# A change to a kernel

A Trainium2 kernel in raw Bass. Each change is traced through the code before it is run; then its result is given, and at the end why.

## The inputs

From the reference program:

~~~python
D_MODEL = 1024
BATCH = 1
SEQ = 512
DEPTH = 2
N_META = 16
EPS = 1e-6
A_HEADS = 4
A_WIDTH = D_MODEL
A_HEAD_DIM = A_WIDTH // A_HEADS
A_CHUNK = 64
B_WIDTH = D_MODEL
B_BLOCKS = 8
B_BLOCK_DIM = B_WIDTH // B_BLOCKS
B_CONV = 4
LRU_C = 8.0
C_HEADS = D_MODEL // 128
C_QK_DIM = D_MODEL // (2 * C_HEADS)
C_V_DIM = 2 * C_QK_DIM
ROT_DIM = C_QK_DIM // 4
ROPE_THETA = 500000.0
Q_BLOCK = 128
D_FF = 4 * D_MODEL
N_AB = (DEPTH + 1) // 2
N_C = DEPTH // 2
AB_SPLITS = [A_WIDTH, A_WIDTH, A_WIDTH, A_WIDTH, A_HEADS, A_HEADS, B_WIDTH, B_WIDTH]
AB_IN = sum(AB_SPLITS)
C_SPLITS = [C_HEADS * 2 * C_QK_DIM, C_HEADS * 2 * C_QK_DIM, C_HEADS * C_V_DIM]
C_IN = sum(C_SPLITS)
HEAD_DIM = 64
N_EVEN = (DEPTH + 1) // 2
N_ODD = DEPTH // 2
NORM_EPS = 1e-6
D_FF_2 = ((8 * D_MODEL // 3 + 255) // 256) * 256
POOL_WINDOWS = (2, 4, 8, 16)
POOL_GROUPS = len(POOL_WINDOWS)
POOL_WIDTH = D_MODEL // 4
POOL_GC = POOL_WIDTH // POOL_GROUPS
ATTN_Q_HEADS = (3 * D_MODEL // 4) // HEAD_DIM
def setup_inputs(seed=0):
    out = dict(first_inputs(seed))
    for name, value in second_inputs(seed + 1).items():
        if name != "x":
            out[name + "_2"] = value
    return out
def setup_inputs(seed=0):
    import zlib
    import numpy as np
    out = dict(_drawn_inputs(seed))
    spreads = {}
    factors = {'lru_b_r': 64.0,
     'lru_b_i': 52.262,
     'ev_sink_2': 8.0,
     'cv_dw_b_2': 6.577,
     'cv_ln_g_2': 4.577,
     'cv_ln_b_2': 26.56,
     'ssm_conv_b_2': 3.775,
     'ssm_D_2': 10.31,
     'ssm_norm_w_2': 5.222}
    for name, (base, spread) in spreads.items():
        noise = np.random.default_rng([zlib.crc32(name.encode()), seed]).standard_normal(out[name].shape)
        drawn = base * np.exp(spread * noise) if base else spread * noise
        out[name] = jnp.asarray(drawn.astype(out[name].dtype))
    for name, factor in factors.items():
        out[name] = (out[name] * factor).astype(out[name].dtype)
    return out
~~~

## The kernel

This version passes the check below. Parts that the changes do not touch are left out, as marked.

~~~python
import math
from contextlib import ExitStack
import numpy as np
import concourse.bass as bass
from concourse import mybir
P = 128
D = 1024
DT = D // P
META = 16
SEQ = 512
T1 = META + SEQ
T2 = SEQ
A_HEADS, A_DIM = 4, 256
CONV1 = 4
LRU_C = 8.0
C_HEADS, C_QK, C_V = 8, 64, 128
# ... lines 17 to 22 left out
HD = 64
# ... lines 24 to 30 left out
CHUNKS = {}
def _plan():
# ... lines 33 to 35 left out
        CHUNKS[name] = n
# ... lines 37 to 48 left out
    def ffn(i):
# ... lines 50 to 84 left out
def build(nc, xT, weights, vecs, mats, lru_w, pool_w, rope1, rope2, pool_inv, out):
    f32, f32r = mybir.dt.float32, mybir.dt.float32r
    ALU, ACT, AX = mybir.AluOpType, mybir.ActivationFunctionType, mybir.AxisListType
    tt, stt, ts = nc.vector.tensor_tensor, nc.vector.scalar_tensor_tensor, nc.vector.tensor_scalar
    mm = nc.tensor.matmul
    ctx = ExitStack()
    with ctx:
# ... lines 92 to 97 left out
        YH, YL = sb("y_hi", [P, DT, T1], f32r), sb("y_lo", [P, DT, T1], f32r)
        RAW = sb("w_raw", [P, 4, DT * P])
        WH, WL = sb("w_hi", [P, 2, DT * P], f32r), sb("w_lo", [P, 2, DT * P], f32r)
        ident = sb("ident", [P, P])
# ... lines 102 to 109 left out
        SM = sb("small", [P, 64])
        ident_b, mask_b = sb("ident_bf16", [P, P], mybir.dt.bfloat16), sb("mask_bf16", [P, P], mybir.dt.bfloat16)
        C_SUM = sb("c_sums", [P, 34])
        COL = sb("columns", [P, 144])
        RS, ACC = sb("scale", [P, T1]), sb("square_sum", [P, T1])
        AR = sb("arena", [P, 35 * T1])
        def area(at, tiles, width=T1):
            return AR[:, at * T1:at * T1 + tiles * width].rearrange("p (f t) -> p f t", t=width)
        G = ctx.enter_context(nc.psum_tensor("psum", [P, 8, 512], f32))
        GF = G[:, :, :].rearrange("p b n -> p (b n)")
        SCR = area(29, 6)
        SQ = [SCR[:, i, :] for i in range(2)]
        VAR, DEV = SCR[:, 4, 0:T2], SCR[:, 5, 0:T2]
        HSQ = [area(i, 1)[:, 0, :] for i in (26, 27, 28, 33)]
        VCOL, SCOL, RCOL = (COL[:, 8 * i:8 * i + 8] for i in range(3))
        HVAR, HDEV, HCOL = (COL[:, 24 + 40 * i:64 + 40 * i] for i in range(3))
# ... lines 126 to 141 left out
        h_ready, h_high, h_low = sem("h_ready"), sem("h_high"), sem("h_low")
        silu_done = sem("silu_done")
        ones_ready = sem("ones_ready")
        out_done = sem("out_done")
        st = {k: sem(k) for k in (
            "lru_w", "lru_sp", "lru_xc", "lru_ps", "lru_sg", "lru_ex", "lru_v", "lru_sq", "lru_h", "lru_ge",
# ... lines 148 to 154 stand in the diff
            "o_fe", "o_gp", "o_gt", "o_gu", "o_dg", "o_w", "o_m", "o_y", "o_yd", "o_z", "o_g", "o_gc", "o_mu", "o_xm", "o_sl")}
        block = ctx.enter_context(nc.Block())
        def is1(n):
            return n < CHUNKS["c_out"]
        def slots(n):
            return 2 if is1(n) else 4
# ... lines 161 to 202 left out
        def split_high(act, n, i, c):
# ... lines 204 to 206 left out
            nc.scalar.activation(WH[:, (n + c) % 2, :], RAW[:, (n + c) % 4, :], ACT.Copy).then_inc(high_ready, 1)
        def pool_stream(pool, begin, end):
            def one(n, i, c):
                pool.wait_ge(high_ready, 4 * i + n + c + 1)
                nc.gpsimd.tensor_tensor(WL[:, (n + c) % 2, :], RAW[:, (n + c) % 4, :], WH[:, (n + c) % 2, :],
                                        ALU.subtract).then_inc(low_ready, 1)
            fours(pool, end - begin, lambda i, c: one(begin, i, c))
        def product(pe, n, count, hi, lo, kt=8, start=0, follow=False, parts=None):
            w = width(n)
            if start >= count:
                return
            if not start and not follow and parts is None:
                pe.wait_ge(psum_free, n + 4)
            def step(i, c, waits=False):
                pe.wait_ge(low_ready, 4 * i + n + c + 1)
                pe.wait_ge(psum_free, 4 * i + n + c - slots(n) + 1 + 4)
                o = acc(n, c)
                banks = o.shape[1]
                ws = (n + c) % 2
                last = None
                for k in range(kt):
                    if waits:
                        pe.wait_ge(h_low, parts + k + 1)
                    for p, (wt, x) in enumerate(((WH, hi), (WH, lo), (WL, hi))):
                        for a in range(banks):
                            last = mm(o[:, a, :], wt[:, ws, k * P:k * P + P],
                                      x[:, k, a * (w // banks):(a + 1) * (w // banks)],
                                      start=(k == 0 and p == 0), stop=(k == kt - 1 and p == 2))
                last.then_inc(tile_done, 1)
            if parts is not None:
                step(0, 0, True)
                start = 1
            fours(pe, count, step, start=start)
# ... lines 240 to 260 left out
        def take_scaled_add(dve, n, count, dst, w):
            def step(i, c):
# ... lines 263 to 265 left out
                tt(toks(t, n), acc(n, c), toks(RS[:, 0:w], n), ALU.mult).then_inc(psum_free, 1)
# ... lines 267 to 269 left out
        def norm_act(act, name, srcs, w, beside=None):
            q, base, size = NORMS[name]
            for f, src in enumerate(srcs):
                if base + f >= 2:
                    act.wait_ge(sum_in, base + f - 1)
                nc.scalar.activation(SCR[:, (base + f) % 2, 0:w], src, ACT.Square).then_inc(sq_in, 1)
# ... lines 276 to 278 left out
            nc.scalar.activation(SCR[:, 5, 0:w], SCR[:, 4, 0:w], ACT.Sqrt).then_inc(std_in, 1)
# ... lines 280 to 290 left out
        def norm_dve_stats(dve, name, w, dims):
# ... lines 292 to 296 left out
            nc.vector.reciprocal(SCR[:, 4, 0:w], SCR[:, 5, 0:w])
            dve.drain()
        def split_act(act, name, his, w, start=0):
            for f, hi in enumerate(his, start):
                tmp = SCR[:, 2 + f % 2, 0:w]
                act.wait_ge(h_ready, READY_AT[name] + f + 1)
                nc.scalar.activation(hi, tmp, ACT.Copy).then_inc(h_high, 1)
        def norm_split_dve(dve, srcs, gains, his, los, w, base):
            n = len(srcs)
            def make(f):
                stt(SCR[:, 2 + f % 2, 0:w], srcs[f], gains[f], SCR[:, 4, 0:w], ALU.mult,
# ... lines 308 to 311 left out
            for f in range(n):
                dve.wait_ge(h_high, base + f + 1)
                if f < 2:
                    dve.drain()
                tt(los[f], SCR[:, 2 + f % 2, 0:w], his[f], ALU.subtract).then_inc(h_low, 1)
# ... lines 317 to 320 left out
        SPLIT_AT, READY_AT = {}, {}
        order = [("lru", 8), ("mh", 8)]
        order += [(f"mlp0_{p}", f) for p, f in enumerate(FF1_PARTS)] + [("ch", 8)]
        order += [(f"mlp1_{p}", f) for p, f in enumerate(FF1_PARTS)]
        def ffn_order(i):
            return [(f"ffn{i}_{p}", f) for p, f in enumerate(FF2_PARTS)]
        order += ffn_order(0) + [("e_pool", 2), ("e_attn", 6)] + ffn_order(1) + ffn_order(2)
        order += [("o_g", 4), ("ssm", 8)] + ffn_order(3)
        at = ready = 0
        for name, size in order:
# ... lines 331 to 337 stand in the diff
        SCALES = ["mix0", "mlp0", "mix1", "mlp1"]
        PREPS = ["mix0", "mlp0", "mix1", "mlp1", "f0", "even", "f1", "f2", "odd", "f3"]
        PREP_GAIN = {"mix0": ("norm_mix", 0), "mlp0": ("norm_mlp", 0), "mix1": ("norm_mix", 1), "mlp1": ("norm_mlp", 1),
                     "f0": ("norm_w_2", 0), "even": ("norm_w_2", 2), "f1": ("norm_w_2", 4), "f2": ("norm_w_2", 6),
                     "odd": ("norm_w_2", 8), "f3": ("norm_w_2", 10)}
        SUMS = ["mix0", "mlp0", "mix1", "mlp1", "final", "f0p", "evenp", "f1p", "f2p", "oddp", "f3p"]
        SQUARES = {}
# ... lines 345 to 347 left out
        def resid(block2):
            return [H[:, f, META:T1] if block2 else H[:, f, :] for f in range(DT)]
# ... lines 350 to 356 left out
        def square(act, name, f, src, w):
            dst = ACC if f == 0 else SQ[f % 2]
            nc.scalar.activation(dst[:, 0:w], src, ACT.Square).then_inc(squared, 1)
# ... lines 360 to 364 left out
        def parts_of(name):
            return (YH, YL) if name == "mix0" else (XH, XL)
        def high_part(act, name, f, w):
            r = resid(not wide(name))[f]
            nc.scalar.activation(parts_of(name)[0][:, f, 0:w], r, ACT.Copy, scale=prep_gain(name, f)).then_inc(x_high, 1)
        def low_part(dve, name, f, w):
# ... lines 371 to 373 left out
            stt(lo[:, f, 0:w], r, prep_gain(name, f), hi[:, f, 0:w], ALU.mult, ALU.subtract).then_inc(x_low, 1)
# ... lines 375 to 389 left out
        def root_act(act, name, w):
            act.wait_ge(mean_ready, SUMS.index(name) + 1)
            n = len(token_tiles(w))
            nc.scalar.activation(SCOL[:, 0:n], VCOL[:, 0:n], ACT.Sqrt).then_inc(dev_ready, 1)
        def root_dve(dve, name, w, scale=1.0):
# ... lines 395 to 399 left out
            nc.vector.reciprocal(RCOL[:, 0:n], SCOL[:, 0:n]).then_inc(root_ready, 1)
        def scale_act(act, name, w, func):
            act.wait_ge(spread, SUMS.index(name) + 1)
            nc.scalar.activation(RS[:, 0:w], GF[:, 3072:3072 + w], func).then_inc(scale_ready, 1)
        WIDE_SUMS = ["f0", "even", "f1", "f2", "odd", "f3"]
        def first_tiles(pe, name, n, more=None):
# ... lines 406 to 410 left out
            def passes(c, k):
                o = acc(n, c)
                parts = o.shape[1]
# ... lines 414 to 431 left out
            else:
                for k in range(DT):
# ... lines 434 to 437 left out
                    src = ACC if k == 0 else SQ[k % 2]
                    mm(G[:, 4, :], ones[:, :], src[:, 0:T2], start=(k == 0), stop=(k == DT - 1)).then_inc(wide_summed, 1)
        def first_act(act, name, n, func=ACT.Copy):
# ... lines 441 to 444 left out
            else:
                split_high(act, n + 2, 0, 0)
                act.wait_ge(wide_mean, WIDE_SUMS.index(name) + 1)
                nc.scalar.activation(DEV, VAR, ACT.Sqrt).then_inc(wide_dev, 1)
# ... lines 449 to 469 left out
        def tail_dve(dve, n, name, w, finish, low):
# ... lines 471 to 475 left out
            for f in range(DT):
# ... lines 477 to 479 left out
                dve.sem_inc(psum_free, 1)
# ... lines 481 to 502 left out
        def post_dve(dve, name, g, scale, y=None):
# ... lines 504 to 506 left out
            if name == "final":
                for f in range(DT + 2):
                    if f < DT:
                        stt(r[f], r[f], g[f], ps, ALU.mult, ALU.mult).then_inc(updated, 1)
                    if f >= 2:
                        low_part(dve, AFTER[name], f - 2, T2)
            else:
                y = YF if y is None else y
                def term(f):
                    stt(SCR[:, 2 + f % 2, 0:T2], y[:, f, 0:T2], g[f], ps, ALU.mult, ALU.mult).then_inc(term_ready, 1)
# ... lines 517 to 530 left out
        def heads_pe(pe, heads, size, base, bc, w, beside=None):
            tiles = token_tiles(w)
            nt = len(tiles)
            if beside:
                beside(0)
            for h in range(heads):
                pe.wait_ge(hn_sq, base + size * (h + 1))
                for j, (t0, _, _) in enumerate(tiles):
                    for e in range(size):
                        last = mm(G[:, 4, nt * h + j:nt * h + j + 1], HSQ[(size * h + e) % 4][:, t0:t0 + P], ones[:, 0:1],
                                  start=(e == 0), stop=(e == size - 1))
                last.then_inc(hn_sum, 1)
            if beside:
                beside(1)
            pe.wait_ge(hn_rec, 1 if base == 0 else 2)
            for h in range(heads):
                if beside and h == heads // 2:
                    beside(2)
                if h >= 2:
                    pe.wait_ge(hn_used, bc + h - 1)
                for j, (t0, t1, m) in enumerate(tiles):
                    last = mm(GF[:, HB[h % 2] + t1:HB[h % 2] + t1 + m],
                              HCOL[:, nt * h + j:nt * h + j + 1].broadcast_to([P, P]), ident[:, t1 - t0:t1 - t0 + m],
                              start=True, stop=True)
                last.then_inc(hn_bc, 1)
            if beside:
                beside(3)
        HB = (2048, 3072)
        def heads_act(act, name, src, heads, size, base, bc, hi, w, beside=None):
            cols = len(token_tiles(w)) * heads
            for i in range(heads * size):
                if i >= 4:
                    act.wait_ge(hn_sum, bc + (i - 4) // size + 1)
                nc.scalar.activation(HSQ[i % 4][:, 0:w], src[:, i, 0:w], ACT.Square).then_inc(hn_sq, 1)
            if beside:
                beside(1)
            act.wait_ge(hn_var, 1 if base == 0 else 2)
            nc.scalar.activation(HDEV[:, 0:cols], HVAR[:, 0:cols], ACT.Sqrt).then_inc(hn_dev, 1)
            if not beside:
                split_act(act, name, [hi[:, i, 0:w] for i in range(heads * size)], w)
                return
            n = heads * size
            for k in range(2):
                beside(2 + k)
                split_act(act, name, [hi[:, i, 0:w] for i in range(k * n // 2, (k + 1) * n // 2)], w, k * n // 2)
            beside(4)
        def heads_dve(dve, name, src, heads, size, dims, g, base, bc, hi, lo, w, beside=None, floor=None):
            cols = len(token_tiles(w)) * heads
            if beside:
                beside(0)
            dve.wait_ge(hn_sum, bc + heads)
            if floor is None:
                ts(HVAR[:, 0:cols], G[:, 4, 0:cols], 1.0 / dims, EPS, ALU.mult, ALU.add).then_inc(hn_var, 1)
            else:
                stt(HVAR[:, 0:cols], G[:, 4, 0:cols], 1.0 / dims, floor, ALU.mult, ALU.add).then_inc(hn_var, 1)
            dve.wait_ge(hn_dev, 1 if base == 0 else 2)
            nc.vector.reciprocal(HCOL[:, 0:cols], HDEV[:, 0:cols]).then_inc(hn_rec, 1)
            n = heads * size
            if beside:
                beside(1)
            def make(i):
                h = i // size
                if i % size == 0:
                    dve.wait_ge(hn_bc, bc + h + 1)
                last = stt(SCR[:, 2 + i % 2, 0:w], src[:, i, 0:w], g[i], GF[:, HB[h % 2]:HB[h % 2] + w],
                           ALU.mult, ALU.mult).then_inc(h_ready, 1)
            make(0)
            for i in range(n):
                dve.drain()
                half = beside and i + 1 == n // 2
                if i + 1 < n and not half:
                    make(i + 1)
                dve.wait_ge(h_high, SPLIT_AT[name][0] + i + 1)
                last = tt(lo[:, i, 0:w], SCR[:, 2 + i % 2, 0:w], hi[:, i, 0:w], ALU.subtract).then_inc(h_low, 1)
                if (i + 1) % size == 0:
                    dve.drain()
                    dve.sem_inc(hn_used, 1)
                if half:
                    beside(2)
                    make(i + 1)
            if beside:
                beside(3)
            dve.drain()
# ... lines 614 to 619 left out
        def mlp_act(act, l):
            w = width(CHUNKS[f"mlp{l}_up0"])
            first_act(act, f"mlp{l}", CHUNKS[f"mlp{l}_up0"], ACT.Square)
            for p, f in enumerate(FF1_PARTS):
                n = CHUNKS[f"mlp{l}_up{p}"]
                def hidden(i, c):
                    act.wait_ge(psum_free, 4 * i + n + c + 1 + 4)
                    nc.scalar.activation(YH[:, 4 * i + c, 0:w], SCR[:, 2 + c % 2, 0:w], ACT.Square).then_inc(h_high, 1)
# ... lines 628 to 638 left out
        def mlp_dve(dve, l):
# ... lines 640 to 642 left out
            for p, f in enumerate(FF1_PARTS):
                n, s = CHUNKS[f"mlp{l}_up{p}"], SPLIT_AT[f"mlp{l}_{p}"][0]
                def step(i, c):
# ... lines 646 to 651 left out
                    dve.wait_ge(h_high, 4 * i + s + c + 1)
                    tt(YL[:, 4 * i + c, 0:w], SCR[:, c % 2, 0:w], YH[:, 4 * i + c, 0:w], ALU.subtract).then_inc(h_low, 1)
# ... lines 654 to 670 left out
        def ffn_act(act, i):
            first_act(act, f"f{i}", CHUNKS[f"ffn{i}_up0"])
            for p, f in enumerate(FF2_PARTS):
                n = CHUNKS[f"ffn{i}_up{p}"]
                def work(j, c):
# ... lines 676 to 679 left out
                    else:
                        nc.scalar.activation(YH[:, 2 * j + c // 2, 0:T2], SCR[:, c // 2, 0:T2],
                                             ACT.Copy).then_inc(h_high, 1)
# ... lines 683 to 692 left out
        def ffn_dve(dve, i):
            first_dve(dve, f"f{i}", CHUNKS[f"ffn{i}_up0"])
            for p, f in enumerate(FF2_PARTS):
                n, (s, _) = CHUNKS[f"ffn{i}_up{p}"], SPLIT_AT[f"ffn{i}_{p}"]
                u = i * sum(FF2_PARTS) + sum(FF2_PARTS[:p])
                def step(j, c):
# ... lines 699 to 701 left out
                    if c % 2 == 0:
                        tt(SCR[:, 2 + c // 2, 0:T2], acc(n, c)[:, 0, :], RS[:, 0:T2], ALU.mult).then_inc(psum_free, 1)
# ... lines 704 to 707 left out
                    dve.wait_ge(h_high, 2 * j + s + c // 2 + 1)
                    tt(YL[:, 2 * j + c // 2, 0:T2], SCR[:, c // 2, 0:T2], YH[:, 2 * j + c // 2, 0:T2],
                       ALU.subtract).then_inc(h_low, 1)
# ... lines 711 to 748 left out
        def lru_act(act):
            nc.scalar.activation(SM[:, 8:16], V[:, VEC["lam"]:VEC["lam"] + 8], ACT.Abs)
            act.drain()
            nc.scalar.activation(SM[:, 16:24], SM[:, 8:16], ACT.Exp, scale=-1.0).then_inc(st["lru_sp"], 1)
# ... lines 753 to 759 left out
            for f in range(DT):
# ... lines 761 to 770 left out
                nc.scalar.activation(TH, RG, ACT.Tanh, scale=DECAY[:, f:f + 1]).then_inc(st["lru_ex"], 1)
                split_high(act, CHUNKS["qk"] + 2, f // 2, 2 * (f % 2))
                act.wait_ge(st["lru_v"], f + 1)
                nc.scalar.activation(VV, UU, ACT.Sqrt, scale=-1.0).then_inc(st["lru_sq"], 1)
                act.wait_ge(h_ready, READY_AT["lru"] + f + 1)
                nc.scalar.activation(XH[:, f, :], SCR[:, 2 + f % 2, :], ACT.Copy).then_inc(h_high, 1)
# ... lines 777 to 792 left out
        def lru_dve(dve):
# ... lines 794 to 812 left out
            for f in range(DT):
# ... lines 814 to 816 left out
                stt(UU, UU, 1.0, TH, ALU.add, ALU.mult).then_inc(st["lru_v"], 1)
# ... lines 818 to 831 left out
                dve.wait_ge(h_high, SPLIT_AT["lru"][0] + f + 1)
                tt(XL[:, f, :], SCR[:, 2 + f % 2, :], XH[:, f, :], ALU.subtract).then_inc(h_low, 1)
                dve.drain()
                dve.sem_inc(st["lru_h"], 1)
                for c, dst in enumerate((MQ, MK)):
                    n = CHUNKS["qk"] + 2 * f + c
                    dve.wait_ge(tile_done, n + 1)
                    tt(toks(dst[:, f, :], n), acc(n, 0), toks(RS[:, :], n), ALU.mult).then_inc(psum_free, 1)
# ... lines 840 to 842 left out
        QA, KA, VF = area(0, 8), area(8, 8), area(26, 8)
        VT = AR[:, 16 * T1:16 * T1 + 4 * D].rearrange("p (j m) -> p j m", m=D)
        VT_META = AR[:, 24 * T1:24 * T1 + D]
# ... lines 846 to 856 left out
        def vt_act(act, done, copied, vt, rest):
            for f in range(DT):
# ... lines 859 to 862 left out
                nc.scalar.activation(rest[0:META, P * f:P * f + P], GF[0:META, bank + 512:bank + 640],
                                     ACT.Copy).then_inc(copied, 1)
# ... lines 865 to 871 left out
        def mlstm_pe(pe):
# ... lines 873 to 919 left out
            pe.wait_ge(st["ml_h"], A_HEADS)
# ... lines 921 to 924 left out
        def mlstm_act(act):
# ... lines 926 to 930 left out
            nc.scalar.activation(RE, RE, ACT.Exp, scale=-1.0).then_inc(st["ml_abs"], 1)
# ... lines 932 to 935 left out
            for h in range(A_HEADS):
# ... lines 937 to 940 left out
                nc.scalar.activation(EMB, GF[:, 1024:1024 + T1], ACT.Copy).then_inc(st["ml_bcc"], 1)
# ... lines 942 to 960 left out
        def mlstm_dve(dve):
            for s, row, bias in (("gi", GI, "i_bias"), ("gf", GX, "f_bias")):
# ... lines 963 to 965 left out
                ts(row, row, vec(bias, 0, A_HEADS), None, ALU.add).then_inc(psum_free, 1)
# ... lines 967 to 986 left out
            nc.vector.tensor_copy(ACOL[0:META, 16:20], GF[0:META, 2064:2068]).then_inc(st["ml_col"], 1)
            for h in range(A_HEADS):
                dve.wait_ge(st["ml_bcc"], h + 1)
                for j in range(N_TT):
                    s, r, c0 = N_TT * h + j, tail(j), P * j
                    dve.drain()
                    stt(DM[0:r, c0:c0 + r], NMB[0:r, c0:c0 + r], ACOL[0:r, 4 * j + h:4 * j + h + 1],
# ... lines 994 to 996 left out
                    stt((PM0, PM1)[s % 2][0:r, c0:T1], GF[0:r, c0:T1], A_DIM ** -0.5, DM[0:r, c0:T1],
# ... lines 998 to 1001 left out
                nc.vector.reciprocal(RC2, RC)
# ... lines 1003 to 1012 left out
            heads_dve(dve, "mh", MQ, A_HEADS, 2, A_DIM, gains("mlstm_norm", 0), 0, 0, YH, YL, T1,
# ... lines 1014 to 1017 left out
        ROT_W = [area(34, 1)[:, 0, :], ACC[:, :]]
        E0, E1 = ([area(26 + 2 * c + i, 1)[:, 0, :] for i in range(2)] for c in range(2))
        PT = AR[:, 30 * T1:30 * T1 + 4 * T2].rearrange("p (j m) -> p j m", m=T2)
        PT_META = AR[0:META, 30 * T1 + 4 * T2:30 * T1 + 5 * T2]
        LAM, GAIN_C, RSUM, SHARE = (SM[:, a:a + 1] for a in (40, 41, 42, 43))
        NEGM = [SM[:, 44 + 2 * i:46 + 2 * i] for i in range(2)]
        SUM0, SUM1 = C_SUM[:, 0:32], [C_SUM[:, 32 + i:33 + i] for i in range(2)]
# ... lines 1025 to 1030 stand in the diff
            return [first] if i < 3 else [first, first + 1]
        def unit_of_pair(use):
            return QT * (use // 5) + min(use % 5, 3)
        def score_parts(n, c):
            h, i = C_UNITS[n]
            w = META + P * (i + 1)
            uses = score_pairs(n)
# ... lines 1038 to 1041 left out
        def score_view(n, c):
            parts = score_parts(n, c)
            b, w = parts[0][0], parts[0][2]
            return G[:, b:b + len(parts), 0:w]
        def rot_pe(pe, f):
            src = (QA, KA)[f // DT]
# ... lines 1048 to 1050 left out
            for a in range(2):
                last = mm(G[:, 4 + a, 0:T1 // 2], rot1, src[:, f % DT, a * (T1 // 2):(a + 1) * (T1 // 2)],
                          start=True, stop=True)
            last.then_inc(st["c_rot"], 1)
        def rope_dve(dve, f):
            src = (QA, KA)[f // DT][:, f % DT, :]
            dve.drain()
            tt(ROT_W[0], src, ROPE[:, 0, :], ALU.mult)
# ... lines 1059 to 1061 left out
            tt(src, ROT_W[0], ROT_W[1], ALU.add).then_inc(st["c_rope"], 1)
        def values_pe(pe, f):
# ... lines 1064 to 1068 left out
            nc.tensor.transpose(G[0:META, O_BANK, 0:P], VF[:, f, 0:META], ident[:, :]).then_inc(st["c_vt"], 1)
        def values_act(act, f):
            act.wait_ge(st["c_vt"], f + 1)
            nc.scalar.activation(VT[:, :, P * f:P * f + P],
                                 G[:, T_BANK, :].rearrange("p (j m) -> p j m", m=P), ACT.Copy)
            nc.scalar.activation(VT_META[0:META, P * f:P * f + P], G[0:META, O_BANK, 0:P],
                                 ACT.Copy).then_inc(st["c_vc"], 1)
        def diff_pe(pe):
            first_tiles(pe, "mix1", CHUNKS["cq"])
            product(pe, CHUNKS["cq"], 8, XH, XL, start=2, follow=True)
            for f in range(DT):
                rot_pe(pe, f)
                product(pe, CHUNKS["ck"] + f, 1, XH, XL, follow=True)
            for f in range(DT):
                rot_pe(pe, DT + f)
                product(pe, CHUNKS["cv"] + f, 1, XH, XL, follow=True)
# ... lines 1085 to 1091 left out
            def scores(n):
                h, i = C_UNITS[n]
                t0 = META + P * i
                held = score_pairs(n)[-1] - 3
                if held >= 0:
                    pe.wait_ge(st["c_e"], unit_of_pair(held) + 1)
                for a in range(len(score_parts(n, 0))):
                    for c in range(2):
                        bank, k0, k1 = score_parts(n, c)[a]
                        rows = slice(C_QK * c, C_QK * c + C_QK)
                        mm(G[:, bank, 0:k1 - k0], QA[rows, h, t0:t0 + P], KA[rows, h, k0:k1], start=True, stop=k1 <= t0)
                for c in range(2):
# ... lines 1104 to 1141 stand in the diff
            act_idle(act, CHUNKS["ck"], 8)
            for f in range(DT):
                act_idle(act, CHUNKS["cv"] + f, 1)
                if f:
                    values_act(act, f - 1)
            values_act(act, DT - 1)
            act.wait_ge(st["c_lam"], 1)
            nc.scalar.activation(SM[:, 52:54], SM[:, 50:52], ACT.Exp).then_inc(st["c_lex"], 1)
            def exponents(n):
                act.wait_ge(st["c_mx"], n + 1)
                if n >= 2:
                    act.wait_ge(st["c_pt"], n - 1)
                w = META + P * (C_UNITS[n][1] + 1)
                for c, (e, total) in enumerate(((E0[n % 2], SUM0[:, n:n + 1]), (E1[n % 2], SUM1[n % 2]))):
                    s = score_view(n, c)
# ... lines 1157 to 1175 stand in the diff
            cl = V[:, VEC["c_lambda"]:VEC["c_lambda"] + 256].rearrange("p (a b m) -> p a b m", a=2, b=2)
            lp = SCR[:, 2, 0:128].rearrange("p (a m) -> p a m", a=2)
            tt(lp, cl[:, :, 0, :], cl[:, :, 1, :], ALU.mult)
            dve.drain()
            nc.vector.reduce_sum(SM[:, 50:52], lp, AX.X).then_inc(st["c_lam"], 1)
            nc.vector.tensor_copy(ident_b[:, :], ident[:, :])
            nc.vector.tensor_copy(mask_b[:, :], mask_le).then_inc(st["c_mask"], 1)
            n = CHUNKS["cq"]
            take(dve, n, 8, lambda ps, i, c: stt(toks(QA[:, 4 * i + c, :], n), ps, C_QK ** -0.5, toks(RS[:, :], n),
# ... lines 1185 to 1192 left out
            tt(LAM, SM[:, 53:54], SM[:, 52:53], ALU.subtract)
            dve.drain()
            ts(LAM, LAM, -LAMBDA_INIT, None, ALU.add)
            ts(GAIN_C, vec("subln"), 1.0 - LAMBDA_INIT, None, ALU.mult)
            def maxima(n):
                dve.wait_ge(st["c_s"], n + 1)
                h, i = C_UNITS[n]
                if i < 3:
                    bank = score_parts(n, 0)[0][0]
                    last = nc.vector.reduce_max(NEGM[n % 2], G[:, bank:bank + 2, 0:META + P * (i + 1)], AX.X, negate=True)
# ... lines 1203 to 1206 left out
            def head_out(h):
                dve.wait_ge(st["c_pv"], h + 1)
                nc.vector.tensor_copy(QA[:, h, 0:T2], G[:, O_BANK, :]).then_inc(st["c_o"], 1)
            maxima(0)
            for n, (h, i) in enumerate(C_UNITS):
                if n + 1 < len(C_UNITS):
# ... lines 1213 to 1215 left out
                w = META + P * (i + 1)
                dve.wait_ge(st["c_e"], n + 1)
                nc.vector.reciprocal(RSUM, SUM1[n % 2])
                dve.drain()
                stt(SHARE, RSUM, LAM, SUM0[:, n:n + 1], ALU.mult, ALU.mult)
                dve.drain()
                stt(E0[n % 2][:, 0:w], E1[n % 2][:, 0:w], SHARE, E0[n % 2][:, 0:w], ALU.mult,
                    ALU.add).then_inc(st["c_pd"], 1)
                if i == 0 and h:
                    head_out(h - 1)
            head_out(C_HEADS - 1)
            dve.drain()
            tt(SUM0, SUM0, SUM0, ALU.mult)
# ... lines 1229 to 1235 stand in the diff
        def final_act(act):
            post_act(act, "final")
        def final_dve(dve):
            post_dve(dve, "final", gains("norm_final", 0), 1.0)
        EU, EQ, EK, EV, KD = area(0, 2), area(2, 6), area(8, 2), area(10, 2), area(12, 4)
        EVT = AR[:, 16 * T1:16 * T1 + 4 * 256].rearrange("p (j m) -> p j m", m=256)
# ... lines 1242 to 1247 left out
        EMX, ENM, ESUM, ESK, ERS = (SM[:, a:a + 4] for a in (0, 4, 8, 12, 16))
# ... lines 1249 to 1252 left out
        def even_pe(pe):
            first_tiles(pe, "even", CHUNKS["eu"])
            for s, m in (("eq", 6), ("ek", 2), ("ev", 2)):
                product(pe, CHUNKS[s], m, XH, XL, follow=True)
            pe.wait_ge(psum_free, CHUNKS["e_out"] + 4)
            for f in range(2):
                last = None
                for j in range(NB):
                    last = nc.tensor.transpose(G[:, 4 + f, P * j:P * j + P], EV[:, f, P * j:P * j + P], ident[:, :])
                last.then_inc(st["e_vt"], 1)
            for f in range(10):
# ... lines 1264 to 1266 left out
                if f < 6:
                    last = mm(G[:, bank + 1, :], rot2, EQ[:, f, 0:T2], start=True, stop=True)
# ... lines 1269 to 1279 left out
            pe.wait_ge(h_low, split_end("e_pool"))
# ... lines 1281 to 1296 left out
            for h in range(Q_HEADS):
# ... lines 1298 to 1308 left out
                if h % 2 == 0 and h:
                    pe.wait_ge(h_low, SPLIT_AT["e_attn"][0] + h // 2)
# ... lines 1311 to 1317 left out
        def even_act(act):
# ... lines 1319 to 1323 left out
            for f in range(2):
                act.wait_ge(st["e_vt"], f + 1)
                nc.scalar.activation(EVT[:, :, P * f:P * f + P],
                                     G[:, 4 + f, :].rearrange("p (j m) -> p j m", m=P), ACT.Copy).then_inc(st["e_vc"], 1)
            split_act(act, "e_pool", [YH[:, f, 0:T2] for f in range(2)], T2)
            def pair_high(p):
                act.wait_ge(st["e_pv"], 2 * p + 2)
                nc.scalar.activation(YH[:, 2 + p, 0:T2], G[:, 7, :], ACT.Copy).then_inc(h_high, 1)
            for h in range(Q_HEADS):
# ... lines 1333 to 1335 left out
                for n in range(NB):
                    w = P * (band(n)[1] - band(n)[0] + 1)
                    nc.scalar.activation(EPM[:, n, 0:w], G[:, n, 0:w], ACT.Exp, bias=ENM[:, n:n + 1],
                                         scale=HD ** -0.5, accum_out=ESUM[:, n:n + 1])
# ... lines 1340 to 1345 left out
                nc.scalar.activation(EPT[:, :, :], GF[:, 2048:2048 + 10 * P].rearrange("p (j m) -> p j m", m=P),
                                     ACT.Copy).then_inc(st["e_ptc"], 1)
# ... lines 1348 to 1372 left out
        def even_dve(dve):
# ... lines 1374 to 1395 left out
            for f in range(2):
                dve.wait_ge(h_high, SPLIT_AT["e_pool"][0] + f + 1)
                tt(YL[:, f, 0:T2], SCR[:, 2 + f, 0:T2], YH[:, f, 0:T2], ALU.subtract).then_inc(h_low, 1)
            def pair_low(p):
                dve.wait_ge(h_high, SPLIT_AT["e_attn"][0] + p + 1)
                tt(YL[:, 2 + p, 0:T2], G[:, 7, :], YH[:, 2 + p, 0:T2], ALU.subtract).then_inc(h_low, 1)
# ... lines 1402 to 1507 left out
        def odd_act(act):
# ... lines 1509 to 1517 left out
            def step(i, c):
                split_high(act, CHUNKS["xbc"] + 2, i, c)
                if not (isinstance(i, int) and 4 * i + c == CONV_K // 2):
                    for e in range(2):
                        for f in range(2):
                            x, wj = tap(2 + f, 8 * i + 2 * c + 1 + e)
                            act.wait_ge(st["o_gu"], 16 * i + 4 * c + 2 * e + f + 1)
                            nc.scalar.activation(TAP[2 * e + f], x, ACT.Copy, scale=wj).then_inc(st["o_gt"], 1)
# ... lines 1526 to 1536 left out
            act.wait_ge(st["o_g"], 1)
# ... lines 1538 to 1540 left out
            for f in range(4):
                nc.scalar.activation(YH[:, f, 0:T2], CO[f], ACT.Copy).then_inc(h_high, 1)
            act.wait_ge(h_low, split_end("o_g"))
            for f in range(DT):
                act.wait_ge(st["o_xt"], f + 1)
                nc.scalar.activation(XST[:, :, P * f:P * f + P],
                                     G[:, 5 + f % 2, :].rearrange("p (j m) -> p j m", m=P), ACT.Copy).then_inc(st["o_xc"], 1)
            def sums(h):
# ... lines 1549 to 1551 left out
                nc.scalar.activation(FE[h % 2], G[:, 4:6, :], ACT.Copy).then_inc(st["o_fe"], 1)
            sums(0)
            for h in range(SSM_HEADS):
                for j in range(NB):
# ... lines 1556 to 1571 left out
                    act.sem_inc(st["o_w"], 1)
# ... lines 1573 to 1586 left out
        def odd_dve(dve):
# ... lines 1588 to 1605 left out
            def step(i, c):
# ... lines 1607 to 1609 left out
                tt(x[:, 2:2 + T2], acc(CHUNKS["xbc"], c)[:, 0, :], RS[:, 0:T2], ALU.mult).then_inc(psum_free, 1)
# ... lines 1611 to 1629 left out
            dve.sem_inc(st["o_gc"], 1)
# ... lines 1631 to 1646 left out
            tt(ER, SR, OA, ALU.subtract).then_inc(st["o_dt"], 2)
# ... lines 1648 to 1651 left out
            last.then_inc(st["o_g"], 1)
# ... lines 1653 to 1656 left out
            for f in range(4):
                dve.wait_ge(h_high, SPLIT_AT["o_g"][0] + f + 1)
                tt(YL[:, f, 0:T2], CO[f], YH[:, f, 0:T2], ALU.subtract).then_inc(h_low, 1)
            dve.wait_ge(st["o_si"], 16 + 1)
            dve.drain()
            def diagonal(t):
# ... lines 1663 to 1669 left out
                stt(wd[:, P:2 * P], FE[h % 2][:, 1, d0:d1], COLS[:, 128 + 32 * j + 16 + h:128 + 32 * j + 17 + h], mask_le,
                    ALU.subtract, ALU.subtract).then_inc(st["o_dg"], 1)
# ... lines 1672 to 1718 left out
        def _(sp):
# ... lines 1720 to 1724 left out
            for dst, src in ((ident[:, :], mats[:, 0, :]), (LRU_W, lru_w), (MATS[:, :, :], mats[:, 1:9, :]),
                             (PW[:, :, :], pool_w), (ROPE[:, :, :], rope1)):
                sp.dma_start(dst, src).then_inc(const_loaded, 16)
            stream(sp)
            for f in range(DT):
                sp.wait_ge(updated, 8 * UPDATES.index("f3p") + f + 1)
                sp.dma_start(out[P * f:P * f + P, :], H[:, f, META:T1]).then_inc(out_done, 16)
            sp.wait_ge(out_done, 16 * DT)
        @block.gpsimd
        def _(pool):
            at = 0
            for name, stage in (("f0p", "eu"), ("evenp", "ffn1_up0"), ("f1p", "ffn2_up0"),
# ... lines 1737 to 1741 left out
                if name == "oddp":
# ... lines 1743 to 1745 left out
                    pool.sem_inc(st["o_gu"], 4)
                    def step(i, c):
                        pool.wait_ge(high_ready, 4 * i + n + c + 1)
                        nc.gpsimd.tensor_tensor(WL[:, (n + c) % 2, :], RAW[:, (n + c) % 4, :], WH[:, (n + c) % 2, :],
                                                ALU.subtract).then_inc(low_ready, 1)
# ... lines 1751 to 1759 left out
                    pool.sem_inc(st["o_gc"], 1)
# ... lines 1761 to 1967 left out
~~~

## The check

Each version is built for the chip and then run in the instruction-level simulator with its race detector on. The run must end, and the outputs must be finite and agree with the reference within bounds. A version can fail by a data race, a semaphore race, a deadlock, NaN or inf, wrong values, a read of memory that it has not written, or a refusal by the build. The simulator fills memory that was never written with NaN and refuses most reads of bytes that still belong to an earlier tile.

## Change 1, to the kernel above

~~~diff
--- before.py
+++ after.py
@@ -148,7 +148,7 @@
             "ml_gate", "ml_abs", "ml_m", "ml_em", "ml_tr", "ml_col", "ml_vt", "ml_vc", "ml_bc", "ml_bcc",
             "ml_s", "ml_dg", "ml_d", "ml_p", "ml_pv", "ml_h", "ml_sig", "ml_rc", "ml_og",
             "c_lam", "c_lex", "c_mask", "c_rot", "c_rope", "c_vt", "c_vc", "c_s", "c_mx", "c_e", "c_pd", "c_pt",
-            "c_ptc", "c_pv", "c_o",
+            "c_ptc", "c_pv", "c_o", "c_ss", "c_dev", "c_root", "c_on", "c_ot",
             "e_pool", "e_pm", "e_rot", "e_rope", "e_vt", "e_vc", "e_s", "e_mx", "e_e", "e_p", "e_pt", "e_ptc",
             "e_pv", "e_o", "inv_loaded",
             "o_dt", "o_ab", "o_a", "o_tr", "o_col", "o_cv", "o_si", "o_xt", "o_xc", "o_cb", "o_bc",
@@ -331,7 +331,7 @@
             SPLIT_AT[name] = (at, size)
             READY_AT[name] = ready
             at += size
-            if not (name.startswith(("mlp0_", "mlp1_", "ffn")) or name in ("e_attn", "o_g")):
+            if not (name.startswith(("mlp0_", "mlp1_", "ffn")) or name in ("ch", "e_attn", "o_g")):
                 ready += size
         def split_end(name):
             return sum(SPLIT_AT[name])
@@ -1025,6 +1025,9 @@
         QT = T2 // P
         C_UNITS = [(h, i) for h in range(C_HEADS) for i in range(QT)]
         T_BANK, O_BANK = 6, 7
+        C_SS, C_DEV, C_ROOT = (COL[:, 32 * i:32 * i + 32] for i in range(3))
+        def transposed(n):
+            return n + 1 + (n + 1) // QT
         def score_pairs(n):
             h, i = C_UNITS[n]
             first = 5 * h + i
@@ -1104,38 +1107,48 @@
                     bank, k0, _ = score_parts(n, c)[-1]
                     last = mm(G[:, bank, t0 - k0:t0 - k0 + P], ident_b[:, :], mask_b[:, :], start=False, stop=True)
                 last.then_inc(st["c_s"], 1)
-            def head_values(h):
-                pe.wait_ge(st["c_ptc"], QT * (h + 1))
-                mm(G[:, O_BANK, :], VT_META[0:META, P * h:P * h + P], PT_META[:, :], start=True, stop=False)
-                for b in range(QT):
-                    last = mm(G[:, O_BANK, P * b:T2], VT[:, b, P * h:P * h + P], PT[:, b, P * b:T2],
-                              start=False, stop=(b == QT - 1))
-                last.then_inc(st["c_pv"], 1)
+            def values(n):
+                h, i = C_UNITS[n]
+                pe.wait_ge(st["c_ptc"], transposed(n))
+                if i == 0 and h:
+                    pe.wait_ge(st["c_o"], h)
+                out = G[:, O_BANK, P * i:P * i + P]
+                mm(out, PT_META[:, P * i:P * i + P], VT_META[0:META, P * h:P * h + P], start=True, stop=False)
+                for b in range(i + 1):
+                    last = mm(out, PT[:, b, P * i:P * i + P], VT[:, b, P * h:P * h + P], start=False, stop=(b == i))
+                if i == QT - 1:
+                    last.then_inc(st["c_pv"], 1)
             scores(0)
             scores(1)
             for n, (h, i) in enumerate(C_UNITS):
                 if n + 2 < len(C_UNITS):
                     scores(n + 2)
-                if i == 0 and h:
-                    head_values(h - 1)
                 pe.wait_ge(st["c_pd"], n + 1)
                 if n:
-                    pe.wait_ge(st["c_ptc"], n)
+                    pe.wait_ge(st["c_ptc"], transposed(n - 1))
                 e = E0[n % 2]
                 for b in range(i + 1):
                     k0 = META + P * b
-                    nc.tensor.transpose(G[:, T_BANK, P * b:P * b + P], e[:, k0:k0 + P], ident[:, :])
+                    last = nc.tensor.transpose(G[:, T_BANK, P * b:P * b + P], e[:, k0:k0 + P], ident[:, :])
                 if i < 3:
-                    to = G[0:META, T_BANK, 384:512]
-                else:
-                    to = G[0:META, O_BANK, 0:P]
-                    if h:
-                        pe.wait_ge(st["c_o"], h)
-                nc.tensor.transpose(to, e[:, 0:META], ident[:, :]).then_inc(st["c_pt"], 1)
-            head_values(C_HEADS - 1)
-            heads_pe(pe, C_HEADS, 1, 8, A_HEADS, T2)
+                    last = nc.tensor.transpose(G[0:META, T_BANK, 384:512], e[:, 0:META], ident[:, :])
+                last.then_inc(st["c_pt"], 1)
+                if n:
+                    values(n - 1)
+                if i == 3:
+                    pe.wait_ge(st["c_ptc"], transposed(n) - 1)
+                    nc.tensor.transpose(G[0:META, T_BANK, 384:512], e[:, 0:META], ident[:, :]).then_inc(st["c_pt"], 1)
+            values(len(C_UNITS) - 1)
+            for h in range(C_HEADS):
+                pe.wait_ge(st["c_on"], 2 * h + 2)
+                if h >= 4:
+                    pe.wait_ge(h_low, SPLIT_AT["ch"][0] + h - 3)
+                for i in range(QT):
+                    last = nc.tensor.transpose(G[:, h % 4, P * i:P * i + P], QA[:, h, P * i:P * i + P], ident[:, :])
+                last.then_inc(st["c_ot"], 1)
             pe.wait_ge(psum_free, CHUNKS["c_out"] + 4)
-            product(pe, CHUNKS["c_out"], 8, YH, YL, parts=SPLIT_AT["ch"][0])
+            pe.wait_ge(h_low, split_end("ch"))
+            product(pe, CHUNKS["c_out"], 8, YH, YL, follow=True)
         def diff_act(act):
             first_act(act, "mix1", CHUNKS["cq"])
             act_idle(act, CHUNKS["cq"], 8, start=1)
@@ -1157,19 +1170,44 @@
                     last = nc.scalar.activation(e[:, 0:w].rearrange("p (a t) -> p a t", a=s.shape[1]), s, ACT.Exp,
                                                 bias=NEGM[n % 2][:, c:c + 1], accum_out=total)
                 last.then_inc(st["c_e"], 1)
+            def squares(h):
+                act.drain()
+                act.wait_ge(st["c_o"], h + 1)
+                for i in range(QT):
+                    last = nc.scalar.activation(RS[:, P * i:P * i + P], QA[:, h, P * i:P * i + P], ACT.Square,
+                                                accum_out=C_SS[:, QT * h + i:QT * h + i + 1])
+                last.then_inc(st["c_ss"], 1)
             exponents(0)
             for n, (h, i) in enumerate(C_UNITS):
                 if n + 1 < len(C_UNITS):
                     exponents(n + 1)
-                if i == 0 and h:
+                if h and i < 3:
                     act.wait_ge(st["c_pv"], h)
-                act.wait_ge(st["c_pt"], n + 1)
-                nc.scalar.activation(PT[:, 0:i + 1, P * i:P * i + P],
-                                     G[:, T_BANK, 0:P * i + P].rearrange("p (j m) -> p j m", m=P), ACT.Copy)
-                src = G[0:META, T_BANK, 384:512] if i < 3 else G[0:META, O_BANK, 0:P]
-                nc.scalar.activation(PT_META[:, P * i:P * i + P], src, ACT.Copy).then_inc(st["c_ptc"], 1)
-            act.wait_ge(st["c_o"], C_HEADS)
-            heads_act(act, "ch", QA, C_HEADS, 1, 8, A_HEADS, YH, T2)
+                act.wait_ge(st["c_pt"], transposed(n) - (i == 3))
+                last = nc.scalar.activation(PT[:, 0:i + 1, P * i:P * i + P],
+                                            G[:, T_BANK, 0:P * i + P].rearrange("p (j m) -> p j m", m=P), ACT.Copy)
+                if i == 3:
+                    last.then_inc(st["c_ptc"], 1)
+                    act.wait_ge(st["c_pt"], transposed(n))
+                nc.scalar.activation(PT_META[:, P * i:P * i + P], G[0:META, T_BANK, 384:512],
+                                     ACT.Copy).then_inc(st["c_ptc"], 1)
+                if i == 2 and h:
+                    squares(h - 1)
+            squares(C_HEADS - 1)
+            act.wait_ge(st["c_dev"], 1)
+            nc.scalar.activation(C_DEV, C_DEV, ACT.Sqrt).then_inc(st["c_dev"], 1)
+            act.wait_ge(st["c_root"], 1)
+            def scaled(h):
+                for i in range(2):
+                    last = nc.scalar.activation(QA[:, h, P * i:P * i + P], QA[:, h, P * i:P * i + P], ACT.Copy,
+                                                scale=C_ROOT[:, QT * h + i:QT * h + i + 1])
+                last.then_inc(st["c_on"], 1)
+            scaled(0)
+            for h in range(C_HEADS):
+                if h + 1 < C_HEADS:
+                    scaled(h + 1)
+                act.wait_ge(st["c_ot"], h + 1)
+                nc.scalar.activation(YH[:, h, 0:T2], G[:, h % 4, :], ACT.Copy, scale=GAIN_C).then_inc(h_high, 1)
             tail_act(act, CHUNKS["c_out"], "mlp1", resid(True), T2, True)
         def diff_dve(dve):
             first_dve(dve, "mix1", CHUNKS["cq"])
@@ -1229,7 +1267,22 @@
             dve.drain()
             ts(SUM0, SUM0, EPS, None, ALU.mult)
             dve.drain()
-            heads_dve(dve, "ch", QA, C_HEADS, 1, C_V, [GAIN_C] * C_HEADS, 8, A_HEADS, YH, YL, T2, floor=SUM0)
+            dve.wait_ge(st["c_ss"], C_HEADS)
+            stt(C_DEV, C_SS, 1.0 / C_V, SUM0, ALU.mult, ALU.add).then_inc(st["c_dev"], 1)
+            dve.wait_ge(st["c_dev"], 2)
+            nc.vector.reciprocal(C_ROOT, C_DEV)
+            dve.drain()
+            dve.sem_inc(st["c_root"], 1)
+            def scaled(h):
+                o = QA[:, h, 2 * P:4 * P].rearrange("p (j m) -> p j m", m=P)
+                r = C_ROOT[:, QT * h + 2:QT * h + 4].rearrange("p (j m) -> p j m", m=1)
+                tt(o, o, r.broadcast_to([P, 2, P]), ALU.mult).then_inc(st["c_on"], 1)
+            scaled(0)
+            for h in range(C_HEADS):
+                if h + 1 < C_HEADS:
+                    scaled(h + 1)
+                dve.wait_ge(h_high, SPLIT_AT["ch"][0] + h + 1)
+                stt(YL[:, h, 0:T2], G[:, h % 4, :], GAIN_C, YH[:, h, 0:T2], ALU.mult, ALU.subtract).then_inc(h_low, 1)
             dve.drain()
             r = resid(True)
             tail_dve(dve, CHUNKS["c_out"], "mlp1", T2, lambda ps, f: tt(r[f], ps[:, 0, :], r[f], ALU.add), True)
~~~

### Trace

Step 1. Hunks in order.
- Semaphore list: adds c_ss, c_dev, c_root, c_on, c_ot.
- READY_AT: "ch" no longer advances `ready`, since h_ready increments for "ch" disappear.
- Names: C_SS, C_DEV, C_ROOT are COL columns 0:32, 32:64, 64:96; `transposed(n)` = n+1+(n+1)//4.
- PE: per-head `head_values` becomes per-unit `values(n)` in bank 7, token-major. The meta transpose of i=3 moves from bank 7 to bank 6. Final transposes of QA go into banks 0 to 3. c_out runs after all of "ch".
- ACT: adds `squares` (RS scratch, C_SS), splits the i=3 copy, and replaces heads_act with Sqrt, `scaled` and a YH copy.
- DVE: replaces heads_dve with variance, reciprocal, `scaled` and a YL split.

Step 2. c_pt and c_ptc counts. `transposed` gives 1, 2, 3, 5 for n=0..3, then 6 for n=4, 10 for n=7, 40 for n=31. PE increments c_pt once per unit and twice at i=3, so after n=3 it is 5. ACT increments c_ptc the same way. At n=3 PE raises c_pt to 4; ACT waits `transposed(n) - (i == 3)` = 4, copies PT, and raises c_ptc to 4. PE waits 4, writes the meta transpose at columns 384:512, c_pt=5; ACT waits 5 and copies. The counts agree, and the overwrite of 384:512 follows the PT read.

Step 3. Does the unchanged `act.wait_ge(st["c_pt"], n - 1)` in `exponents` now undercount? For n=6 it asks 5, yet unit 4's transposes of E0[0] end at 6. However, `exponents(6)` is called in iteration 5, after iteration 4 waited on `transposed(4)` = 6. For n=31 iteration 29 has likewise waited on transposed(29) = 37. E0 is protected by that later wait.

Step 4. PT reuse and progress at the head boundary, n=4. ACT waits `c_pv` >= 1 before writing PT. PE at n=4 issues scores(6), waits c_pd 5 and c_ptc 5, transposes, then `values(3)` increments c_pv. DVE raises c_pd to 5 before `head_out(0)`, which waits c_pv 1 and raises c_o. At n=5 PE runs `values(4)`, which waits c_ptc 6 and `c_o` 1; ACT reaches 6 after c_pv. No cycle appears. The last unit: `values(31)` waits 40, which ACT reaches after the second c_pt; then c_pv=8 and head_out(7) proceeds.

Step 5. Bank 7 accumulation. `out` is 128 columns of bank 7; each unit starts with `start=True`. The Trainium skill's PSUM page says that clears the bits over the whole bank but not the data, and units run one after another on PE, so finished columns keep their sums. The product has PT[k, q] stationary and VT[k, v] moving, hence tokens on partitions. DVE's read of bank 7 is closed by c_pv before it and by `pe.wait_ge(st["c_o"], h)` after it.

Step 6. Squares and statistics. `squares(h-1)` at i=2 waits c_o >= h; DVE raised that at i=0 of head h. It writes RS, last read by the cq/ck/cv scaling, which DVE issued before any head_out, and starts with a drain against its own earlier scratch writes. COL 0:24 held the mix1 root, consumed before attention. C_SS has index 4h+i, the same as SUM0[:, n]. All 32 columns are written before `dve.wait_ge(st["c_ss"], C_HEADS)`. c_dev goes 1 by DVE, 2 by ACT, and ACT's increment follows its wait for 1, so that shared semaphore is ordered. c_root follows a drain.

Step 7. Arithmetic of the new norm. Sum of squares / 128 + EPS·SUM0² per token, square root, reciprocal, then per-partition scaling of token-major QA; the transpose yields v on partitions, where GAIN_C is a [P,1] scale. The forms fit. `r.broadcast_to([P, 2, P])` pairs with o of [P, 2, P].

Step 8. Who can satisfy `pe.wait_ge(st["c_on"], 2 * h + 2)`? Two engines increment c_on: ACT's `scaled(h)` for blocks 0 and 1, `last.then_inc(st["c_on"], 1)`, and DVE's `scaled(h)` for blocks 2 and 3, `.then_inc(st["c_on"], 1)`. For h=0 the wait asks 2, meant as one of each.
ACT after c_root runs `scaled(0)`, then in the loop `scaled(1)`, and only then waits c_ot 1. That gives two increments from ACT with no wait on DVE. DVE likewise runs `scaled(0)` and `scaled(1)` before waiting for h_high. So c_on = 2 can be {ACT 0, DVE 0}, {ACT 0, ACT 1} or {DVE 0, DVE 1}.
With {ACT 0, ACT 1}, PE transposes QA[:, 0, 256:512] while DVE's in-place multiply may be unfinished; with {DVE 0, DVE 1}, columns 0:256 are exposed.

Step 9. Does some other wait separate the two? PE waits on nothing else between c_on and the transposes at h < 4; for h >= 4 the h_low wait concerns the older head. ACT reaches `scaled(2)` only after c_ot 1 and h_high 1, and DVE only after h_high 1 and its h_low work. At h=1 the wait asks 4: ACT can supply 0, 1, 2 and DVE 0 only, so the fault repeats. At h=7 the last value is 16, the full total, which is sound. For earlier heads no line closes it.

Step 10. Likely timing. By the Trainium skill's VectorE cost table an fp32 tensor_tensor of 256 columns takes roughly 0.35 to 0.45 µs, and two 128-column ACT copies somewhat more together. DVE 0 and ACT 0 would often both land before DVE 1, so the values may well come out right. That is timing only; the order is not enforced, and a detector working from ordering would see it.

Step 11. Remaining places. Banks 0 to 3: head 4 reuses bank 0 after h_low base+1, which follows ACT's h_high and DVE's read of head 0. c_out waits `split_end("ch")`, so its products start after the last split. h_high and h_low still rise by 8 for "ch". hn_* increments for "ch" vanish with their waits.

Step 12. Weighing. The loop counts, PT reuse, statistics and banks hold. The one fault is c_on, counted by two engines, each able to run a head ahead, so the wait for 2h+2 can be met by different increments. The data race on QA follows from that same wait. The expected first report is the semaphore race, with a plain data race on QA as the next possibility.

Verdict before the run: it fails with a semaphore race (chance of passing: 7 in 100).

### Result

The version failed with a semaphore race.

~~~text
SemaphoreRace: PE (I-19802) waits for semaphore $199 c_on >= 2, which can be met by Activation (I-2084) (incremented it to 1), Activation (I-2086) (incremented it to 2) and also by DVE (I-7585) (incremented it to 3), DVE (I-7586) (incremented it to 4): on hardware the wait may pass after either.
~~~

## Trying a fix

Step 8 found it: PE's first wait, c_on >= 2, can be met by Activation I-2084 and I-2086 (its heads 0 and 1) or by DVE I-7585 and I-7586. PE needs a separate count per engine; DVE can continue its own c_root, leaving c_on to Activation.

~~~diff
--- before.py
+++ after.py
@@ -1141,5 +1141,6 @@
             values(len(C_UNITS) - 1)
             for h in range(C_HEADS):
-                pe.wait_ge(st["c_on"], 2 * h + 2)
+                pe.wait_ge(st["c_on"], h + 1)
+                pe.wait_ge(st["c_root"], h + 2)
                 if h >= 4:
                     pe.wait_ge(h_low, SPLIT_AT["ch"][0] + h - 3)
@@ -1277,5 +1278,5 @@
                 o = QA[:, h, 2 * P:4 * P].rearrange("p (j m) -> p j m", m=P)
                 r = C_ROOT[:, QT * h + 2:QT * h + 4].rearrange("p (j m) -> p j m", m=1)
-                tt(o, o, r.broadcast_to([P, 2, P]), ALU.mult).then_inc(st["c_on"], 1)
+                tt(o, o, r.broadcast_to([P, 2, P]), ALU.mult).then_inc(st["c_root"], 1)
             scaled(0)
             for h in range(C_HEADS):
~~~

Activation alone raises c_on, so h + 1 covers its half of head h; DVE alone raises c_root, to 1 after the reciprocal and to h + 2 after head h. ACT's wait for c_root >= 1 stays sound because later increments follow the counted one on DVE. No wait cycle appears, since both engines issue head h before waiting on PE's result for it. The remaining risk is a hidden fault in bank reuse, accumulation or the left-out lines. Chance of passing: 82 in 100.

The patched version passed the check.

The pass confirms the split count in the simulator; the patched version was not run on a chip. The patch cures the fault: both halves of head `h` must be finished before PE transposes it, and ACT and DVE may still run a head ahead. It gives up no part of the change, but `c_root` now carries two meanings, the reciprocal first and the heads after it. No other printed wait needs the same mend.

## Why change 1 failed

The rule, from the message, is that a wait must not be satisfiable by different increments that nothing orders. Before the change `heads_dve` did the scaling on one engine, and the product waited on `h_low`, which DVE alone raises.

A chip could be harmed too. The Trainium skill's architecture page says that the engines synchronize only through semaphores, so PE could transpose a half of QA that is still being scaled (not run).

The trace in hindsight. The trace's verdict was right, and Step 8 decided it: its cases of two increments from one engine are those that the message lists.

Step 10 is loose: "roughly 0.35 to 0.45 µs" is credited to the cost table, but that table gives (58 + 256) / 0.96, about 0.33 µs; the page's measured fp32 formula gives (256 + 151) / 0.96, about 0.42 µs. Nothing rested on it.

The data race on QA that Step 12 named as the next possibility comes from the same wait; the patched version's two waits remove it.

The pass bears out, for the simulator, the counts of Steps 2 to 4 and the bank reuse of Steps 5 and 11. Step 6's claim about the last read of RS rests partly on left-out lines. Its finding that the shared `c_dev` is ordered also stands: the patched version keeps that semaphore and passes.

To carry over. When one job is split over two engines that increment the same semaphore, check whether the waited total can be reached, by one engine alone or by both together, while one half of the awaited turn is still open, because the other engine has run a turn ahead. If it can, and nothing orders those increments, the total does not show that both halves are done.
